# A change to a kernel

A Trainium2 kernel in raw Bass for eight cores. Each change is traced through the code before it is run; then its result is given, and at the end why.

## The reference

~~~python
import math
import jax, jax.numpy as jnp
from jax import lax
D_MODEL = 1024
BATCH = 4
SEQ = 8192
DEPTH = 1
MEM_LEN = 256
MIX_WIDTH = D_MODEL
ATT_WIDTH = MIX_WIDTH // 2
CONV_WIDTH = MIX_WIDTH - ATT_WIDTH
ATT_HEADS = 4
ATT_HEAD_DIM = ATT_WIDTH // ATT_HEADS
QK_DIM = ATT_HEAD_DIM // 2
QK_TOTAL = ATT_HEADS * 2 * QK_DIM
CONV_GROUPS = 4
CONV_GROUP_DIM = CONV_WIDTH // CONV_GROUPS
CONV_KERNEL = 31
IN_COLS = 2 * QK_TOTAL + ATT_WIDTH + 2 * CONV_WIDTH
MEM_HEADS = 4
MEM_HEAD_DIM = D_MODEL // MEM_HEADS
D_FF = -(-8 * D_MODEL // (3 * 256)) * 256
Q_BLOCK = 128
LN_EPS = 1e-5
DEEPNORM_ALPHA = (2 * DEPTH) ** 0.25
DEEPNORM_BETA = (8 * DEPTH) ** -0.25
def layer_norm(x, g, b):
    xf = x.astype(jnp.float32)
    mu = xf.mean(-1, keepdims=True)
    var = jnp.square(xf - mu).mean(-1, keepdims=True)
    return ((xf - mu) * lax.rsqrt(var + LN_EPS) * g.astype(jnp.float32) + b.astype(jnp.float32)).astype(x.dtype)
def rms_norm(x, g):
    xf = x.astype(jnp.float32)
    return xf * lax.rsqrt(jnp.mean(xf * xf, -1, keepdims=True) + LN_EPS) * g.astype(jnp.float32)
def alibi_slopes(n_heads):
    return jnp.exp2(-8.0 * jnp.arange(1, n_heads + 1, dtype=jnp.float32) / n_heads)
def diff_attention(q, k, v, lam, slopes):
    b, s, h, _, dk = q.shape
    nb = s // Q_BLOCK
    qb = q.reshape(b, nb, Q_BLOCK, h, 2, dk).transpose(1, 0, 2, 3, 4, 5)
    vf = v.astype(jnp.float32)
    k_pos = jnp.arange(s)
    scale = dk ** -0.5
    def block(args):
        q_blk, i = args
        q_pos = i * Q_BLOCK + jnp.arange(Q_BLOCK)
        dist = q_pos[:, None] - k_pos[None, :]
        bias = -slopes[:, None, None] * dist.astype(jnp.float32)
        logits = jnp.einsum('bqhcd,bkhcd->bhcqk', q_blk, k,
                            preferred_element_type=jnp.float32) * scale + bias[None, :, None]
        logits = jnp.where(dist[None, None, None] >= 0, logits, -jnp.inf)
        p = jax.nn.softmax(logits, axis=-1)
        a = p[:, :, 0] - lam * p[:, :, 1]
        return jnp.einsum('bhqk,bkhe->bqhe', a, vf)
    out = lax.map(block, (qb, jnp.arange(nb)))
    return out.transpose(1, 0, 2, 3, 4).reshape(b, s, h, -1)
def causal_depthwise_conv(u, w, bias):
    c = u.shape[-1]
    out = lax.conv_general_dilated(u, w[:, None, :].astype(u.dtype), window_strides=(1,),
                                   padding=((w.shape[0] - 1, 0),),
                                   dimension_numbers=('NWC', 'WIO', 'NWC'),
                                   feature_group_count=c)
    return out + bias
def setup_inputs(seed: int = 0) -> dict:
    key = jax.random.key(seed)
    ks = iter(jax.random.split(key, 40))
    def nrm(shape, scale):
        return jax.random.normal(next(ks), shape, jnp.float32) * scale
    def gain(shape):
        return 1.0 + nrm(shape, 0.02)
    L = DEPTH
    d = {}
    d["x"] = nrm((BATCH, SEQ, D_MODEL), 1.0)
    d["mem"] = nrm((BATCH, MEM_LEN, D_MODEL), 1.0)
    d["in_norm_g"] = gain((D_MODEL,))
    d["in_norm_b"] = nrm((D_MODEL,), 0.02)
    d["w_in"] = nrm((L, D_MODEL, IN_COLS), D_MODEL ** -0.5)
    d["lambda_q1"] = nrm((L, QK_DIM), 0.1)
    d["lambda_k1"] = nrm((L, QK_DIM), 0.1)
    d["lambda_q2"] = nrm((L, QK_DIM), 0.1)
    d["lambda_k2"] = nrm((L, QK_DIM), 0.1)
    d["subln_g"] = gain((L, ATT_HEAD_DIM))
    d["conv_w"] = nrm((L, CONV_KERNEL, CONV_WIDTH), CONV_KERNEL ** -0.5)
    d["conv_b"] = nrm((L, CONV_WIDTH), 0.02)
    d["conv_norm_g"] = gain((L, CONV_WIDTH))
    d["conv_norm_b"] = nrm((L, CONV_WIDTH), 0.02)
    d["w_pw"] = nrm((L, CONV_WIDTH, CONV_WIDTH), CONV_WIDTH ** -0.5)
    d["b_pw"] = nrm((L, CONV_WIDTH), 0.02)
    d["w_o"] = nrm((L, MIX_WIDTH, D_MODEL), DEEPNORM_BETA * MIX_WIDTH ** -0.5)
    d["ln1_g"] = gain((L, D_MODEL))
    d["ln1_b"] = nrm((L, D_MODEL), 0.02)
    d["w_q_mem"] = nrm((L, D_MODEL, D_MODEL), D_MODEL ** -0.5)
    d["w_kv_mem"] = nrm((L, D_MODEL, 2 * D_MODEL), D_MODEL ** -0.5)
    d["w_o_mem"] = nrm((L, D_MODEL, D_MODEL), DEEPNORM_BETA * D_MODEL ** -0.5)
    d["ln2_g"] = gain((L, D_MODEL))
    d["ln2_b"] = nrm((L, D_MODEL), 0.02)
    d["w_gate"] = nrm((L, D_MODEL, D_FF), D_MODEL ** -0.5)
    d["w_up"] = nrm((L, D_MODEL, D_FF), D_MODEL ** -0.5)
    d["w_down"] = nrm((L, D_FF, D_MODEL), DEEPNORM_BETA * D_FF ** -0.5)
    d["ln3_g"] = gain((L, D_MODEL))
    d["ln3_b"] = nrm((L, D_MODEL), 0.02)
    return d
def reference(x, mem, in_norm_g, in_norm_b, w_in, lambda_q1, lambda_k1, lambda_q2, lambda_k2,
              subln_g, conv_w, conv_b, conv_norm_g, conv_norm_b, w_pw, b_pw, w_o, ln1_g, ln1_b,
              w_q_mem, w_kv_mem, w_o_mem, ln2_g, ln2_b, w_gate, w_up, w_down, ln3_g, ln3_b):
    bsz, s, _ = x.shape
    slopes = alibi_slopes(ATT_HEADS)
    x = layer_norm(x, in_norm_g, in_norm_b)
    for l in range(DEPTH):
        lam_init = 0.8 - 0.6 * math.exp(-0.3 * l)
        proj = x @ w_in[l]
        q, k, v, c_val, c_gate = jnp.split(
            proj, [QK_TOTAL, 2 * QK_TOTAL, 2 * QK_TOTAL + ATT_WIDTH,
                   2 * QK_TOTAL + ATT_WIDTH + CONV_WIDTH], axis=-1)
        q = q.reshape(bsz, s, ATT_HEADS, 2, QK_DIM)
        k = k.reshape(bsz, s, ATT_HEADS, 2, QK_DIM)
        v = v.reshape(bsz, s, ATT_HEADS, ATT_HEAD_DIM)
        lam = (jnp.exp(jnp.sum(lambda_q1[l] * lambda_k1[l]).astype(jnp.float32))
               - jnp.exp(jnp.sum(lambda_q2[l] * lambda_k2[l]).astype(jnp.float32)) + lam_init)
        att = diff_attention(q, k, v, lam, slopes)
        att = rms_norm(att, subln_g[l]) * (1.0 - lam_init)
        att = att.reshape(bsz, s, ATT_WIDTH).astype(x.dtype)
        glu = c_val * jax.nn.sigmoid(c_gate)
        c = causal_depthwise_conv(glu, conv_w[l], conv_b[l])
        c = layer_norm(c.reshape(bsz, s, CONV_GROUPS, CONV_GROUP_DIM),
                       conv_norm_g[l].reshape(CONV_GROUPS, CONV_GROUP_DIM),
                       conv_norm_b[l].reshape(CONV_GROUPS, CONV_GROUP_DIM)).reshape(bsz, s, CONV_WIDTH)
        c = jax.nn.silu(c) @ w_pw[l] + b_pw[l]
        mix = jnp.concatenate([att, c], axis=-1) @ w_o[l]
        x = layer_norm(DEEPNORM_ALPHA * x + mix, ln1_g[l], ln1_b[l])
        qc = (x @ w_q_mem[l]).reshape(bsz, s, MEM_HEADS, MEM_HEAD_DIM)
        kc, vc = jnp.split(mem @ w_kv_mem[l], 2, axis=-1)
        kc = kc.reshape(bsz, -1, MEM_HEADS, MEM_HEAD_DIM)
        vc = vc.reshape(bsz, -1, MEM_HEADS, MEM_HEAD_DIM)
        logits = jnp.einsum('bshd,bmhd->bhsm', qc, kc,
                            preferred_element_type=jnp.float32) * (MEM_HEAD_DIM ** -0.5)
        p = jax.nn.softmax(logits, axis=-1)
        ca = jnp.einsum('bhsm,bmhd->bshd', p, vc.astype(jnp.float32)).reshape(bsz, s, D_MODEL).astype(x.dtype)
        x = layer_norm(DEEPNORM_ALPHA * x + ca @ w_o_mem[l], ln2_g[l], ln2_b[l])
        hdn = jax.nn.silu(x @ w_gate[l]) * (x @ w_up[l])
        x = layer_norm(DEEPNORM_ALPHA * x + hdn @ w_down[l], ln3_g[l], ln3_b[l])
    return x
~~~

## The kernel

This version passes the check below. Parts that the changes do not touch are left out, as marked.

~~~python
import math
from collections import namedtuple
from contextlib import ExitStack
import numpy as np
import ml_dtypes
import concourse.bass as bass
import concourse.mybir as mybir
from concourse.bass_utils import run_bass_kernel_spmd
F32 = mybir.dt.float32
BF16 = mybir.dt.bfloat16
AF = mybir.ActivationFunctionType
ALU = mybir.AluOpType
AX = mybir.AxisListType
D = 1024
SEQ = 8192
NOWN = 4096
NBLK = 64
NQT = 8
DFF = 2816
NFT = 22
MEM = 256
EPS = 1e-5
# ... lines 23 to 29 stand in the diff
C_G0, C_B0, C_G1, C_B1, C_G2, C_B2 = 0, 8, 16, 24, 32, 40
C_CB, C_CNG, C_CNB, C_BPW, C_SUB, C_CW = 48, 52, 56, 60, 64, 65
NCOLP = 192
class Sig:
# ... lines 34 to 39 left out
    def mark(self, *key):
        self.n += self.step
        self.val[key] = self.n
        return self.sem, self.step
    def at(self, *key):
        return self.sem, self.val.get(key, 0) if self.filling else self.val[key]
    def now(self):
        return self.sem, self.n
# ... lines 48 to 54 left out
    def wait_ge(self, sem, val):
        if val > self.seen.get(id(sem), 0):
            self.seen[id(sem)] = val
            self.h.wait_ge(sem, val)
class Arena:
    def __init__(self, U, nbytes):
        self.U = U
        self.nbytes = nbytes
        self.off = 0
    def mark(self):
        return self.off
    def reset(self, m):
        self.off = m
    def alloc(self, shape, dt):
        n = 1
        for s in shape[1:]:
            n *= s
        esz = 2 if dt == BF16 else 4
        size = (n * esz + 63) // 64 * 64
        assert self.off + size <= self.nbytes, ("SBUF arena overflow", self.off, size, self.nbytes)
        v = self.U[0:shape[0], self.off // 2:self.off // 2 + (n * esz) // 2]
        self.off += size
        if dt == F32:
            v = v.bitcast(F32)
        if len(shape) == 3:
            v = v.rearrange("p (a b) -> p a b", a=shape[1])
        elif len(shape) == 4:
            v = v.rearrange("p (a b c) -> p a b c", a=shape[1], b=shape[2])
        return v
UNITS = [(J, hh, G, m) for J in range(NQT) for hh in range(4) for G in range(J + 1) for m in range(8)]
# ... lines 85 to 94 left out
    for own in range(2):
# ... lines 96 to 105 left out
    for J in range(NQT):
# ... lines 107 to 128 left out
PLAN = make_plan()
PIECE_BANK = {}
# ... lines 131 to 133 left out
for _u in range(-1, NU + 1):
    for _kd, _a, _b, _p, _n in PLAN[_u]:
        if _p == 0:
            _bk = 4 + _n0 % 4 if _u < 0 else 7
            _n0 += 1
            PIECE_BANK[_kd, _a, _b] = _bk
# ... lines 140 to 145 stand in the diff
    if a is None:
        front = [("mtp", dt) for dt in range(8)] + [("kc", nt) for nt in range(8)] + [("vc", v) for v in range(4)]
        back = []
    else:
# ... lines 150 to 213 left out
    for hh in range(4):
# ... lines 215 to 296 left out
_held = {}
for _s in SCHED:
    for _bk in banks_of(_s):
# ... lines 300 to 310 stand in the diff
POOL_SIGS = ("pool_init", "pool_rs", "pool_fin", "pool_dg", "pool_cn", "pool_ln")
SIG_NAMES = DMA_SIGS + PE_SIGS + ACT_SIGS + DVE_SIGS + POOL_SIGS
Sigs = namedtuple("Sigs", SIG_NAMES)
def build_program():
    nc = bass.Bass("TRN2", target_bir_lowering=False)
    def din(name, shape, dt=F32):
        return nc.dram_tensor(name, list(shape), dt, kind="ExternalInput").ap()
    xkv = din("xkv", [SEQ, D])
# ... lines 319 to 324 left out
    w_o_mem = din("w_o_mem", [D, D])
    w_gate = din("w_gate", [D, DFF])
    w_up = din("w_up", [D, DFF])
    w_down = din("w_down", [DFF, D])
    colp_d = din("colp", [128, NCOLP])
    rowp_d = din("rowp", [8, D])
    lamv_d = din("lamv", [4, 64])
# ... lines 332 to 338 stand in the diff
    y = nc.dram_tensor("y", [NOWN, D], F32, kind="ExternalOutput").ap()
    xs_d = nc.dram_tensor("xs", [NQT, 128, 8, 512], BF16).ap()
    xh_d = nc.dram_tensor("xhs", [NQT, 128, 8, 128], BF16).ap()
# ... lines 342 to 344 left out
    with ExitStack() as st:
        ARENA_BYTES = 212800
        U = st.enter_context(nc.sbuf_tensor("U", [128, ARENA_BYTES // 2], BF16))
        AR = Arena(U, ARENA_BYTES)
        PSt = [st.enter_context(nc.psum_tensor("PS%d" % i, [128, 1024], F32)) for i in range(4)]
        REG = [PSt[i // 2][:, (i % 2) * 512:(i % 2 + 1) * 512] for i in range(8)]
        def bank_bf(bk):
            return REG[bk].bitcast(BF16)
        colp = AR.alloc([128, NCOLP], F32)
# ... lines 354 to 360 stand in the diff
        sc = AR.alloc([128, 16], F32)
        lamt = AR.alloc([128, 2, 64], F32)
        ones_bf = AR.alloc([128, 128], BF16)
        mhalf = AR.alloc([128, 4], F32)
        lnA = AR.alloc([128, NBLK, 2], F32)
        pmark = AR.mark()
        KT = [AR.alloc([128, SEQ], BF16) for hh in range(4)]
        Vt = AR.alloc([128, NBLK, 4, 129], BF16)
        QT = [AR.alloc([128, 512], BF16) for _ in range(NRING)]
# ... lines 370 to 373 left out
        xTa = AR.alloc([128, 8, 512], BF16)
        zba = AR.alloc([128, 4, D], BF16)
        Xa = [AR.alloc([128, D], F32) for _ in range(2)]
        pmark2 = AR.mark()
        Pt = [AR.alloc([128, 2, 512], BF16) for _ in range(3)]
        Osb = AR.alloc([128, 8, 129], F32)
        Osq = Osb.rearrange("p a b -> p (a b)")[:, 0:512].rearrange("p (a b) -> p a b", a=4)
        ft32 = AR.alloc([128, 4, 128], F32)
        attb = AR.alloc([128, 4, 128], BF16)
        ast = [AR.alloc([128, 512], BF16) for _ in range(2)]
        frc = AR.alloc([128, 8], F32)
        fw = AR.alloc([128, 4], F32)
        fss = AR.alloc([128, 4], F32)
# ... lines 387 to 392 stand in the diff
        AR.reset(pmark)
        Fr = [AR.alloc([128, 2048], BF16) for _ in range(NFS)]
        gbt = [[AR.alloc([128, D], F32) for _ in range(2)] for _ in range(2)]
# ... lines 396 to 420 left out
        mv = AR.alloc([128, 4, 4, 2], F32)
# ... lines 422 to 434 left out
        T = Sigs(*[Sig(st.enter_context(nc.semaphore("s_" + n)), 16 if n in DMA_SIGS else 1) for n in SIG_NAMES])
# ... lines 436 to 493 left out
        def sp_phase_b(h, w):
# ... lines 495 to 499 left out
            def load_x(ck):
                h.dma_start(out=R[ck % 2], in_=xkv[ck * 1024:ck * 1024 + 512, :].rearrange(
                    "(j p) d -> p j d", p=128)).then_inc(*(T.xin1 if ck % 2 else T.xin0).mark(ck))
# ... lines 503 to 601 left out
        def pe_phase_b(h, w, mm):
# ... lines 603 to 670 left out
            def tp(ck, li, dt):
# ... lines 672 to 786 left out
        def act_phase_b(h, w):
            for s in SCHED:
# ... lines 789 to 803 left out
                elif k == "ct":
                    m, ct = s[1:3]
                    w.wait_ge(*T.pe_ct.at(m, ct))
                    h.activation(out=siluT[:, ct, :], in_=bank_bf(6 + ct % 2)[:, 0:512], func=AF.Silu,
                                 bias=colp[:, C_CNB + ct:C_CNB + ct + 1],
                                 scale=colp[:, C_CNG + ct:C_CNG + ct + 1]).then_inc(*T.act_cn.mark(m, ct))
                elif k == "pw":
                    m = s[1]
                    for nt in range(4):
                        w.wait_ge(*T.pe_pw.at(m, nt))
                        h.activation(out=cT[:, nt, :], in_=REG[4 + nt], func=AF.Identity,
                                     bias=colp[:, C_BPW + nt:C_BPW + nt + 1], scale=1.0).then_inc(
                            *T.act_pw.mark(m, nt))
                elif k == "z" and s[3] % 2:
# ... lines 818 to 820 left out
                    h.activation(out=zb[:, tb, :], in_=R[ck % 2][:, tb, :], func=AF.Identity,
                                 bias=nmr[:, li, tb:tb + 1], scale=mv[:, li, tb, 1:2]).then_inc(
                        *T.act_ln.mark("z", ck, li, tb))
                elif k == "tp" and s[3] % 2:
# ... lines 825 to 827 left out
                    h.activation(out=(xT[:, dt, 0:512] if li == 1 else xT2[:, dt, :]),
                                 in_=bank_bf(4 + dt % 4)[:, 0:512], func=AF.Identity,
                                 bias=colp[:, b + dt:b + dt + 1], scale=colp[:, g + dt:g + dt + 1]).then_inc(
                        *T.act_tp.mark(ck, li, dt))
                elif k == "q":
                    m, nt = s[1:3]
                    w.wait_ge(*T.pe_q.at(m, nt))
                    h.activation(out=qcT[:, nt, :], in_=REG[4 + nt % 4], func=AF.Identity,
                                 scale=1.0 / 16.0).then_inc(*T.act_q.mark(m, nt))
# ... lines 837 to 869 left out
        def dve_phase_b(h, w):
# ... lines 871 to 908 left out
            for p in (0, 32):
                h.tensor_scalar(out=cbr[p:p + 1, :], in0=tg[0][p:p + 1, :], scalar1=2.0, scalar2=None,
                                op0=ALU.mult).then_inc(*T.dve_init.mark("cb1", p))
            w.wait_ge(*T.dve_init.now())
            h.scalar_tensor_tensor(out=cbr[32:33, :], in0=tg[0][32:33, :], scalar=2.0, in1=cbr[32:33, :], op0=ALU.mult,
                                   op1=ALU.subtract).then_inc(*T.dve_init.mark("cb"))
            for s in SCHED:
                k = s[0]
                if k == "mz":
                    w.wait_ge(*T.xmem.at("mem"))
# ... lines 919 to 921 left out
                elif k == "mtp":
                    w.wait_ge(*T.pe_mem.at("tp", s[1]))
                    h.tensor_copy(out=memT[:, s[1], :], in_=bank_bf(s[1] % 2)[:, 0:256]).then_inc(
                        *T.dve_mem.mark("memT", s[1]))
                elif k == "vc":
                    v = s[1]
                    w.wait_ge(*T.pe_mem.at("vc", v))
                    h.tensor_copy(out=vc[:, v % 2, (v // 2) * 512:(v // 2 + 1) * 512], in_=REG[2 + v % 2]).then_inc(
                        *T.dve_mem.mark("vc", v))
                elif k == "gluh":
                    m = s[1]
                    w.wait_ge(*T.act_glu.at(m, "h"))
                    if m:
                        w.wait_ge(*T.pe_res.at(m - 1, 1, 1, 3))
                    h.scalar_tensor_tensor(out=gluT.rearrange("p a b c -> p (a b) c")[:, :, 0:32],
                                           in0=tg[0].rearrange("p (a b) -> p a b", b=32), scalar=1.0,
                                           in1=REG[6].rearrange("p (a b) -> p a b", b=32),
                                           op0=ALU.add, op1=ALU.mult).then_inc(*T.dve_glu.mark(m, "h"))
                    if m == 0:
                        w.wait_ge(*T.dve_glu.now())
                        h.tensor_scalar(out=gluT[:, :, 0, 0:32], in0=gluT[:, :, 0, 0:32], scalar1=hmask[:, 0:1],
                                        scalar2=None, op0=ALU.mult).then_inc(*T.dve_glu.mark("done", m))
                    else:
                        T.dve_glu.val["done", m] = T.dve_glu.n
                elif k == "glu":
                    m, ct = s[1:3]
                    w.wait_ge(*T.act_glu.at(m, ct))
                    h.scalar_tensor_tensor(out=gluT[:, ct, :, 32:160],
                                           in0=tg[(ct + 1) % 2].rearrange("p (a b) -> p a b", a=4), scalar=1.0,
                                           in1=REG[4 + 2 * (ct % 2)].rearrange("p (a b) -> p a b", a=4),
                                           op0=ALU.add, op1=ALU.mult).then_inc(*T.dve_glu.mark(m, ct))
                elif k == "cn":
                    m, ct = s[1:3]
                    w.wait_ge(*T.pe_conv.at(m, ct))
                    w.wait_ge(*T.dve_cn.now())
                    for tb in range(4):
                        h.bn_stats(out=stc[:, tb, :], in_=REG[4 + ct % 2][:, tb * 128:(tb + 1) * 128]).then_inc(
                            *T.dve_cn.mark("st", m, ct, tb))
                    w.wait_ge(*T.dve_cn.now())
                    for tb in range(4):
                        t = h.bn_aggr(out=mvc[:, ct, tb, :], in_=stc[:, tb, :])
                    t.then_inc(*T.dve_cn.mark("mv", m, ct))
# ... lines 964 to 980 left out
                elif k == "z" and s[3] % 2 == 0:
# ... lines 982 to 984 left out
                    h.tensor_scalar(out=zb[:, tb, :], in0=R[ck % 2][:, tb, :], scalar1=mv[:, li, tb, 0:1],
                                    scalar2=mv[:, li, tb, 1:2], op0=ALU.subtract, op1=ALU.mult).then_inc(
                        *T.dve_ln.mark("z", ck, li, tb))
                elif k == "tp" and s[3] % 2 == 0:
# ... lines 989 to 991 left out
                    h.tensor_scalar(out=(xT[:, dt, 0:512] if li == 1 else xT2[:, dt, :]),
                                    in0=bank_bf(4 + dt % 4)[:, 0:512], scalar1=colp[:, g + dt:g + dt + 1],
                                    scalar2=colp[:, b + dt:b + dt + 1], op0=ALU.mult, op1=ALU.add).then_inc(
# ... lines 995 to 997 left out
                elif k in ("den", "pv1"):
# ... lines 999 to 1002 left out
                    h.tensor_tensor(out=caT[:, nt, :], in0=REG[6 if k == "pv1" else 7], in1=rinv,
                                    op=ALU.mult).then_inc(*T.dve_ca.mark(m, nt))
                elif k == "fgu":
                    a, ft = s[1:3]
                    w.wait_ge(*T.act_ffn.at(a, ft))
                    w.wait_ge(*T.pe_gu.at(a, ft, 1))
                    h.tensor_tensor(out=hT[:, ft, :], in0=sg[ft % 2], in1=REG[2 * (ft % 2) + 1],
                                    op=ALU.mult).then_inc(*T.dve_ffn.mark(a, ft))
# ... lines 1011 to 1020 stand in the diff
            h.dma_start(out=kones, in_=kones_d).then_inc(*T.const.mark("kones"))
            h.dma_start(out=qrows, in_=qrows_d.rearrange("p (a b) -> p a b", a=QTERM)).then_inc(
                *T.const.mark("qrows"))
            h.dma_start(out=btab, in_=btab_d).then_inc(*T.const.mark("btab"))
# ... lines 1025 to 1039 stand in the diff
                    h.dma_start(out=xh_d[k // 2].rearrange("p a (i c) -> p a i c", i=4),
                                in_=xTa.rearrange("p a (i c) -> p a i c", i=4)[:, :, :, 96:128]).then_inc(
                        *T.xsp.mark(k))
            def store_att(J, hh):
                w.wait_ge(*T.dve_ev.at("ft", J, hh))
# ... lines 1045 to 1051 stand in the diff
                    w.wait_ge(*T.pe_piece.at("q", NQT - 1, 3))
                    w.wait_ge(*T.xsp.at(2 * NQT - 1))
                    h.dma_start(out=R[1][:, 0:2, :], in_=memd.rearrange("(j p) d -> p j d", p=128)).then_inc(
                        *T.xmem.mark("mem"))
                    h.dma_start(out=xT[:, :, 0:512], in_=xs_d[0]).then_inc(*T.xtin.mark(0, 0))
                    h.dma_start(out=xT[:, :, 512:640], in_=xh_d[0]).then_inc(*T.xtin.mark(0))
                    h.dma_start(out=R[0], in_=xkv[0:512, :].rearrange("(j p) d -> p j d", p=128)).then_inc(
                        *T.xin0.mark(0))
                    w.wait_ge(*T.pe_qk.at(LAST_OF[NQT - 1, 2]))
                    w.wait_ge(*T.wcast.at("all"))
                    for i in range(NMS):
                        h.dma_start(out=Mr[i], in_=wsm_d[i]).then_inc(*MIN[i].mark(i))
                for kd, a, b, p, n in PLAN[u]:
                    if kd == "tp" and b == 7:
# ... lines 1066 to 1072 stand in the diff
            sp_phase_b(h, w)
        def pool_program(h):
            w = Waits(h)
            h.memset(mhalf, -0.5).then_inc(*T.pool_init.mark("half"))
            for wt, c0, sig in ((wk, 512, T.wk_in), (wv, 1024, T.wv_in), (wq, 0, T.wq_in)):
                h.dma_start(out=wt, in_=w_in[:, c0:c0 + 512].rearrange("(kt p) n -> p kt n", p=128)).then_inc(
                    *sig.mark("w"))
            def rstd(s):
                k, j = s // 4, s % 4
                b = 8 * (k // 2) + (0 if k % 2 else 4) + j
                w.wait_ge(*T.dve_lnA.at("mv", s))
                w.wait_ge(*T.pool_rs.now())
                h.tensor_scalar(out=vtmp[:, 0:1], in0=lnA[:, b, 1:2], scalar1=EPS, scalar2=1.0, op0=ALU.add,
                                op1=ALU.mult).then_inc(*T.pool_rs.mark("v", s))
                w.wait_ge(*T.pool_rs.now())
                h.tensor_tensor(out=lnA[:, b, 1:2], in0=vtmp[:, 0:1], in1=mhalf[:, 0:1], op=ALU.pow).then_inc(
                    *T.pool_rs.mark(s))
            def fin(J, hh):
                w.wait_ge(*T.dve_fin.at("ss", J, hh))
                w.wait_ge(*T.pool_fin.now())
                h.tensor_tensor(out=fg[:, 0, :], in0=frc[:, 0:8:2], in1=frc[:, 0:8:2], op=ALU.mult).then_inc(
                    *T.pool_fin.mark("a", J, hh))
                w.wait_ge(*T.pool_fin.now())
                h.tensor_tensor(out=fg[:, 1, :], in0=fg[:, 0, :], in1=fss, op=ALU.mult).then_inc(
                    *T.pool_fin.mark("b", J, hh))
                w.wait_ge(*T.pool_fin.now())
                h.tensor_scalar(out=fg[:, 0, :], in0=fg[:, 1, :], scalar1=1.0 / 128.0, scalar2=EPS, op0=ALU.mult,
                                op1=ALU.add).then_inc(*T.pool_fin.mark("c", J, hh))
                w.wait_ge(*T.pool_fin.now())
                h.tensor_tensor(out=fg[:, 1, :], in0=fg[:, 0, :], in1=mhalf, op=ALU.pow).then_inc(
                    *T.pool_fin.mark("d", J, hh))
                w.wait_ge(*T.pool_fin.now())
                h.tensor_tensor(out=fg[:, 2, :], in0=fg[:, 1, :], in1=frc[:, 0:8:2], op=ALU.mult).then_inc(
                    *T.pool_fin.mark(J, hh))
            def cast(i):
                if i < NM:
                    nm, _, n = MSLABS[i]
                    dst = wsm_d[i]
                else:
                    nm, _, n = FSLABS[i - NM]
                    dst = wsf_d[i - NM]
                if nm in ("val", "gate", "qm", "fg", "fu"):
# ... lines 1115 to 1127 left out
            w.wait_ge(*T.pool_init.now())
            for s in range(4):
                rstd(s)
            for u in range(-1, NU + 2):
# ... lines 1132 to 1138 left out
                if u == LAST_OF[NQT - 1, 1] + 8:
                    w.wait_ge(*T.pe_qk.at(LAST_OF[NQT - 1, 1]))
# ... lines 1141 to 1149 left out
        def pe_program(h):
            w = Waits(h)
            def mm(out, lhsT, rhs, start, stop):
                return h.matmul(out, lhsT=lhsT, rhs=rhs, start=start, stop=stop, skip_group_check=True)
            def piece(kd, a, b, p, n):
                bk = PIECE_BANK[kd, a, b]
                if p == 0:
                    bank_free(w, (kd, a, b))
                if kd == "tp":
                    for j in range(4):
                        w.wait_ge(*T.dve_lnA.at("z", 4 * a + j))
                        t = h.transpose(out=bank_bf(bk)[:, j * 128:(j + 1) * 128],
                                        in_=zba[:, j, b * 128:(b + 1) * 128], identity=ident)
                elif kd == "ft":
                    w.wait_ge(*T.dve_fin.at("b", a, b))
                    for i in range(4):
# ... lines 1166 to 1172 stand in the diff
                            t = mm(REG[bk], xTa[:, dt, b * 128:(b + 1) * 128], wv[:, dt, :], dt == 0, dt == 7)
                        else:
                            wt = wk if kd == "k" else wq
                            t = mm(REG[bk], wt[:, dt, b * 128:(b + 1) * 128], xTa[:, dt, :], dt == 0, dt == 7)
                if p == n - 1:
                    t.then_inc(*T.pe_piece.mark(kd, a, b))
            def qk(u):
                J, hh, G, m = UNITS[u]
# ... lines 1181 to 1200 stand in the diff
                t.then_inc(*T.pe_qk.mark(u))
# ... lines 1202 to 1208 stand in the diff
                for i in range(i0, 4):
                    for c in range(2):
                        a = 2 * i + c
# ... lines 1212 to 1214 left out
                        last = G == J and m == 2 * i + 1
                        t = mm(Oacc[a], Pt[u % 3][:, c, i * 128:(i + 1) * 128], Vt[:, kb, hh, :],
                               first and a % 3 == 0, last)
                t.then_inc(*T.pe_pv.mark(u))
# ... lines 1219 to 1225 stand in the diff
                if u + 2 < NU:
                    qk(u + 2)
                pv(u)
                for kd, a, b, p, n in PLAN[u]:
                    piece(kd, a, b, p, n)
            for kd, a, b, p, n in PLAN[NU]:
# ... lines 1232 to 1237 stand in the diff
            w.wait_ge(*T.const.at("all"))
            for i in range(2):
                h.tensor_tensor(out=lamt[:, i, :], in0=lamv[:, 2 * i, :], in1=lamv[:, 2 * i + 1, :],
                                op=ALU.mult).then_inc(*T.dve_init.mark("lamt", i))
            w.wait_ge(*T.dve_init.now())
            h.reduce_sum(out=sc[:, 1:3], in_=lamt, axis=AX.X).then_inc(*T.dve_init.mark("lsum"))
            w.wait_ge(*T.act_init.at("lamexp"))
            h.tensor_tensor(out=sc[:, 5:6], in0=sc[:, 4:5], in1=sc[:, 3:4], op=ALU.subtract).then_inc(
                *T.dve_init.mark("lam0"))
            w.wait_ge(*T.dve_init.now())
            h.tensor_scalar(out=sc[:, 5:6], in0=sc[:, 5:6], scalar1=-LAM_INIT, scalar2=None, op0=ALU.add).then_inc(
# ... lines 1249 to 1272 stand in the diff
                w.wait_ge(*T.pe_piece.at(kd, a, b))
                if kd == "tp":
                    if a:
                        w.wait_ge(*T.xsp.at(a - 1))
                    t = h.tensor_scalar(out=xTa[:, b, :], in0=bank_bf(bk)[:, 0:512],
                                        scalar1=colp[:, C_G0 + b:C_G0 + b + 1], scalar2=colp[:, C_B0 + b:C_B0 + b + 1],
                                        op0=ALU.mult, op1=ALU.add)
                elif kd == "k":
                    c0 = first_block(a) * 128
                    t = h.tensor_copy(out=KT[b][:, c0:c0 + 512], in_=REG[bk])
                elif kd == "v":
                    t = h.tensor_copy(out=Vt[:, first_block(a) + b, :, 1:129],
                                      in_=REG[bk].rearrange("p (a b) -> p a b", a=4))
                elif kd == "q":
                    f = 4 * a + b
                    if f >= NRING:
                        w.wait_ge(*T.pe_qk.at(LAST_OF[(f - NRING) // 4, (f - NRING) % 4]))
                    t = h.tensor_scalar(out=QT[f % NRING], in0=REG[bk], scalar1=0.125, scalar2=None, op0=ALU.mult)
                else:
                    f = 4 * a + b
                    w.wait_ge(*T.dve_init.at("subln"))
                    if f >= 2:
                        w.wait_ge(*(T.at1 if f % 2 else T.at0).at(f - 2))
                    t = h.tensor_scalar(out=ast[f % 2], in0=bank_bf(bk)[:, 0:512], scalar1=sc[:, 6:7], scalar2=None,
                                        op0=ALU.mult)
                t.then_inc(*T.dve_ev.mark(kd, a, b))
            def fill(u):
# ... lines 1300 to 1306 stand in the diff
                            ln_stats(s)
                        elif b == 1:
                            ln_stats(s + 1)
                            ln_apply(s)
                        elif b == 2:
                            ln_apply(s + 1)
# ... lines 1313 to 1318 left out
            def copy_out(u):
                J, hh, G, m = UNITS[u]
# ... lines 1321 to 1324 left out
                w.wait_ge(*T.dve_fin.now())
                w.wait_ge(*T.pe_pv.at(u))
                h.tensor_copy(out=Osb[:, a0:a1, :],
                              in_=REG[4 + bi][:, 0:(a1 - a0) * 129].rearrange("p (a b) -> p a b", b=129)).then_inc(
                    *T.dve_oc.mark(4 * J + hh, bi))
            def combine(J, hh):
                w.wait_ge(*T.dve_oc.now())
                h.reciprocal(out=frc, in_=Osb[:, :, 0]).then_inc(*T.dve_fin.mark("r", J, hh))
                w.wait_ge(*T.dve_init.at("subln"))
                w.wait_ge(*T.dve_fin.now())
                h.scalar_tensor_tensor(out=fw, in0=frc[:, 1:8:2], scalar=sc[:, 5:6], in1=Osb[:, 0:8:2, 0],
                                       op0=ALU.mult, op1=ALU.mult).then_inc(*T.dve_fin.mark("w", J, hh))
                w.wait_ge(*T.dve_fin.now())
                for i in range(4):
                    h.scalar_tensor_tensor(out=ft32[:, i, :], in0=Osb[:, 2 * i + 1, 1:129], scalar=fw[:, i:i + 1],
                                           in1=Osb[:, 2 * i, 1:129], op0=ALU.mult, op1=ALU.add).then_inc(
                        *T.dve_fin.mark("t", J, hh, i))
            def squares(J, hh):
                w.wait_ge(*T.dve_fin.now())
                h.tensor_tensor(out=Osq, in0=ft32, in1=ft32, op=ALU.mult).then_inc(*T.dve_fin.mark("sq", J, hh))
                w.wait_ge(*T.dve_fin.now())
                h.reduce_sum(out=fss, in_=Osq, axis=AX.X).then_inc(*T.dve_fin.mark("ss", J, hh))
            def scale(J, hh):
                w.wait_ge(*T.pool_fin.at(J, hh))
                if (J, hh) != (0, 0):
                    w.wait_ge(*T.pe_piece.at("ft", *((J, hh - 1) if hh else (J - 1, 3))))
                for i in range(4):
# ... lines 1352 to 1364 stand in the diff
                for J, hh in fin_at(u, 1):
                    combine(J, hh)
                for J, hh in fin_at(u, 2):
                    squares(J, hh)
                for J, hh in fin_at(u, 3):
                    scale(J, hh)
                if u < NU:
                    fill(u)
                    copy_out(u)
            fill(NU)
        def act_phase_a(h, w):
# ... lines 1376 to 1381 stand in the diff
                bcol = hh * NBT + (64 + J if (G, m) == (0, 0) else 8 * (G - J) + m + BT_OFF)
                w.wait_ge(*T.pe_qk.at(u))
                if u >= 3:
                    w.wait_ge(*T.pe_pv.at(u - 3))
# ... lines 1386 to 1391 stand in the diff
            act_phase_b(h, w)
        def dve_program(h):
            w = Waits(h)
# ... lines 1395 to 1398 left out
        for sig in T:
# ... lines 1400 to 1419 left out
def _consts(parity):
    bf = ml_dtypes.bfloat16
    ident = np.eye(128, dtype=np.float32).astype(bf)
    kp = np.arange(128)[:, None]
# ... lines 1424 to 1439 stand in the diff
            bt[:, h, 64 + J] = bt[:, h, BT_OFF - 8 * J] if parity else NEG
    hmask = np.full((128, 1), 0.0 if parity == 0 else 1.0, np.float32)
    return dict(ident=ident, dmask=dmask, kones=kones.astype(bf), qrows=qrows.reshape(128, -1).astype(bf),
                btab=bt.reshape(128, -1), hmask=hmask)
def kernel(x, mem, in_norm_g, in_norm_b, w_in, lambda_q1, lambda_k1, lambda_q2, lambda_k2,
# ... lines 1445 to 1451 left out
    colp = np.zeros((128, NCOLP), f32)
# ... lines 1453 to 1468 left out
    shared = dict(
# ... lines 1470 to 1475 left out
        colp=colp, rowp=np.ascontiguousarray(rowp), cbrow=np.asarray(conv_b[0], f32).reshape(1, 512), lamv=np.ascontiguousarray(lamv))
    in_maps = []
    for core in range(8):
        b, par = core // 2, core % 2
        xb = x[b].reshape(NBLK, 128, D)
# ... lines 1481 to 1487 left out
        m.update(xkv=xp.reshape(SEQ, D),
                 mem=np.ascontiguousarray(mem[b]))
# ... lines 1490 to 1501 left out
~~~

## The check

Each version is built for the chip and then run in the instruction-level simulator with its race detector on. The run must end, and the outputs must be finite and agree with the reference within bounds. A version can fail by a data race, a semaphore race, a deadlock, NaN or inf, wrong values, a read of memory that it has not written, or a refusal by the build. The simulator fills memory that was never written with NaN and refuses most reads of bytes that still belong to an earlier tile.

## Change 1, to the kernel above

~~~diff
--- before.py
+++ after.py
@@ -23,7 +23,7 @@
 ALPHA = 2.0 ** 0.25
 LAM_INIT = 0.2
 SLOPES = [2.0 ** (-2.0 * (h + 1)) for h in range(4)]
-QTERM = 2
+QTERM = 1
 NEG = -30000.0
 BT_OFF = 56
 NBT = 72
@@ -140,6 +140,14 @@
             PIECE_PREV[_kd, _a, _b] = _last.get(_bk)
             _last[_bk] = (_kd, _a, _b)
 NRING = 6
+def by_act(kd, a, b):
+    if kd == "q":
+        return a == 0 and b % 2 == 1
+    if kd == "tp":
+        return a < 4 and b % 2 == 1
+    if kd in ("k", "v"):
+        return b % 2 == 1 if a < 2 else a < 6
+    return False
 def iteration(it):
     m = it if it < NQT else None
     a = it - 1 if it else None
@@ -300,11 +308,11 @@
         BANK_PREV[_s, _bk] = _held.get(_bk)
         _held[_bk] = _s
 NDG = 62
-DMA_SIGS = ("const", "wk_in", "wv_in", "wq_in", "x0", "x1", "xsp", "at0", "at1", "xmem", "xin0", "xin1", "xtin", "atin",
+DMA_SIGS = ("const", "wk_in", "wv_in", "wq_in", "x0", "x1", "xp0", "xp1", "xp2", "xp3", "xp4", "xp5", "xp6", "xp7", "xsp", "at0", "at1", "xmem", "xin0", "xin1", "xtin", "atin",
             "wcast", "kvin", "cbin", "m0", "m1", "m2", "m3", "f0", "f1", "f2", "f3", "g0", "g1", "out")
 PE_SIGS = ("pe_piece", "pe_qk", "pe_pv", "pe_mem", "pe_tp", "pe_glu", "pe_conv", "pe_ct", "pe_pw", "pe_res", "pe_half",
            "pe_fd", "pe_q", "pe_ca", "pe_gu")
-ACT_SIGS = ("act_init", "act_p", "act_mem", "act_ln", "act_tp", "act_glu", "act_cn", "act_pw", "act_q", "act_pc",
+ACT_SIGS = ("act_init", "act_ev", "act_p", "act_mem", "act_ln", "act_tp", "act_glu", "act_cn", "act_pw", "act_q", "act_pc",
             "act_ca", "act_ffn")
 DVE_SIGS = ("dve_init", "dve_lnA", "dve_ev", "dve_oc", "dve_fin", "dve_mem", "dve_ln", "dve_tp", "dve_r3", "dve_glu",
             "dve_cn", "dve_res", "dve_ca", "dve_ffn")
@@ -332,7 +340,7 @@
     ident_d = din("ident", [128, 128], BF16)
     dmask_d = din("dmask", [128, 128], BF16)
     kones_d = din("kones", [128, 128], BF16)
-    qrows_d = din("qrows", [128, QTERM * 512], BF16)
+    qrows_d = din("qrows", [128, QTERM * 384], BF16)
     btab_d = din("btab", [128, 4 * NBT])
     hmask_d = din("hmask", [128, 1])
     cbrow_d = din("cbrow", [1, 512])
@@ -354,7 +362,7 @@
         ident = AR.alloc([128, 128], BF16)
         dmask = AR.alloc([128, 128], BF16)
         kones = AR.alloc([128, 128], BF16)
-        qrows = AR.alloc([128, QTERM, 512], BF16)
+        qrows = AR.alloc([128, QTERM, 384], BF16)
         btab = AR.alloc([128, 4 * NBT], F32)
         hmask = AR.alloc([128, 1], F32)
         lamv = AR.alloc([128, 4, 64], F32)
@@ -387,6 +395,7 @@
         fg = AR.alloc([128, 4, 4], F32)
         sttA = AR.alloc([128, 2, 2, 6], F32)
         vtmp = AR.alloc([128, 2], F32)
+        Xp = [KT[i // 2][:, 4096 + (i % 2) * 2048:4096 + (i % 2 + 1) * 2048].bitcast(F32) for i in range(8)]
         Oacc = [REG[4 + a // 3][:, (a % 3) * 129:(a % 3) * 129 + 129] for a in range(8)]
         AR.reset(pmark)
         kvw = AR.alloc([128, 8, 2048], BF16)
@@ -1011,10 +1020,25 @@
         def bank_free(w, key):
             prev = PIECE_PREV[key]
             if prev is not None:
-                w.wait_ge(*T.dve_ev.at(*prev))
+                w.wait_ge(*copied(*prev))
+        def copied(kd, a, b):
+            return (T.act_ev if by_act(kd, a, b) else T.dve_ev).at(kd, a, b)
+        XP = (T.xp0, T.xp1, T.xp2, T.xp3, T.xp4, T.xp5, T.xp6, T.xp7)
+        def x_in(s):
+            if s < 8:
+                return Xp[s], XP[s]
+            return Xa[s % 2], (T.x1 if s % 2 else T.x0)
         LASTU = NU - 1
         def sp_program(h):
             w = Waits(h)
+            def load_x(s):
+                k = s // 4
+                b = 8 * (k // 2) + (0 if k % 2 else 4) + s % 4
+                if s >= 10:
+                    w.wait_ge(*T.dve_lnA.at("z", s - 2))
+                h.dma_start(out=x_in(s)[0], in_=xkv[b * 128:(b + 1) * 128, :]).then_inc(*x_in(s)[1].mark(s))
+            for s in range(4):
+                load_x(s)
             h.dma_start(out=colp, in_=colp_d).then_inc(*T.const.mark("colp"))
             h.dma_start(out=ident, in_=ident_d).then_inc(*T.const.mark("ident"))
             h.dma_start(out=dmask, in_=dmask_d).then_inc(*T.const.mark("dmask"))
@@ -1025,15 +1049,9 @@
             h.dma_start(out=hmask, in_=hmask_d).then_inc(*T.const.mark("hmask"))
             h.dma_start(out=lamv, in_=bass.AP(lamv_d.tensor, 0, [[0, 128], [64, 4], [1, 64]])).then_inc(
                 *T.const.mark("all"))
-            def load_x(s):
-                k = s // 4
-                b = 8 * (k // 2) + (0 if k % 2 else 4) + s % 4
-                if s >= 2:
-                    w.wait_ge(*T.dve_lnA.at("z", s - 2))
-                h.dma_start(out=Xa[s % 2], in_=xkv[b * 128:(b + 1) * 128, :]).then_inc(
-                    *(T.x1 if s % 2 else T.x0).mark(s))
             def spill(k):
-                w.wait_ge(*T.dve_ev.at("tp", k, 7))
+                w.wait_ge(*copied("tp", k, 6))
+                w.wait_ge(*copied("tp", k, 7))
                 if k % 2:
                     h.dma_start(out=xs_d[k // 2], in_=xTa).then_inc(*T.xsp.mark(k))
                 else:
@@ -1045,7 +1063,7 @@
                 f = 4 * J + hh
                 h.dma_start(out=at_d[hh, :, J * 512:(J + 1) * 512], in_=ast[f % 2]).then_inc(
                     *(T.at1 if f % 2 else T.at0).mark(f))
-            for s in range(6):
+            for s in range(4, 10):
                 load_x(s)
             for u in range(-1, NU + 1):
                 if u == LAST_OF[NQT - 1, 2] + 1:
@@ -1066,7 +1084,7 @@
                         spill(a)
                     elif p == n - 1 and (kd == "k" and b or kd == "v" and b == 0):
                         s = 4 * (a + 1) + (b + 1 if kd == "k" else 5)
-                        if s < 8 * NQT:
+                        if 10 <= s < 8 * NQT:
                             load_x(s)
                     elif kd == "ft":
                         store_att(a, b)
@@ -1166,7 +1184,8 @@
                         t = h.transpose(out=bank_bf(bk)[:, i * 128:(i + 1) * 128], in_=attb[:, i, :], identity=ident)
                 else:
                     k = 2 * a + 1 if kd == "q" else a
-                    w.wait_ge(*T.dve_ev.at("tp", k, 7))
+                    w.wait_ge(*copied("tp", k, 6))
+                    w.wait_ge(*copied("tp", k, 7))
                     w.wait_ge(*{"k": T.wk_in, "v": T.wv_in, "q": T.wq_in}[kd].at("w"))
                     for dt in range(8 * p // n, 8 * (p + 1) // n):
                         if kd == "v":
@@ -1181,20 +1200,21 @@
                 kb = key_block(G, m)
                 own = m % 2 if G == J else 0
                 q0 = (m // 2) * 128 if G == J else 0
-                w.wait_ge(*T.dve_ev.at("q", J, hh))
-                w.wait_ge(*T.dve_ev.at("k", 2 * G + m % 2, hh))
+                w.wait_ge(*copied("q", J, hh))
+                w.wait_ge(*copied("k", 2 * G + m % 2, hh))
                 if u >= 2:
                     w.wait_ge(*T.act_p.at(u - 2))
                 Qs = QT[(4 * J + hh) % NRING]
-                last = not own and hh >= QTERM
+                shift = hh < QTERM and q0 < 384
+                last = not own and not shift
                 for c in range(2):
                     t = mm(PSt[u % 2][:, c * 512 + q0:(c + 1) * 512],
                            KT[hh][c * 64:(c + 1) * 64, kb * 128:(kb + 1) * 128], Qs[c * 64:(c + 1) * 64, q0:512],
                            True, last)
-                if hh < QTERM:
+                if shift:
                     for c in range(2):
-                        t = mm(PSt[u % 2][:, c * 512 + q0:(c + 1) * 512], kones[c * 64:(c + 1) * 64, :],
-                               qrows[c * 64:(c + 1) * 64, hh, q0:512], False, not own)
+                        t = mm(PSt[u % 2][:, c * 512 + q0:c * 512 + 384], kones[c * 64:(c + 1) * 64, :],
+                               qrows[c * 64:(c + 1) * 64, hh, q0:384], False, not own)
                 if own:
                     for c in range(2):
                         t = mm(PSt[u % 2][:, c * 512 + q0:c * 512 + q0 + 128], ident, dmask, False, True)
@@ -1202,7 +1222,7 @@
             def pv(u):
                 J, hh, G, m = UNITS[u]
                 kb = key_block(G, m)
-                w.wait_ge(*T.dve_ev.at("v", 2 * G + m % 2, m // 2))
+                w.wait_ge(*copied("v", 2 * G + m % 2, m // 2))
                 w.wait_ge(*T.act_p.at(u))
                 f = 4 * J + hh
                 i0 = m // 2 if G == J else 0
@@ -1219,7 +1239,8 @@
             w.wait_ge(*T.const.at("all"))
             for kd, a, b, p, n in PLAN[-1]:
                 piece(kd, a, b, p, n)
-            w.wait_ge(*T.dve_ev.at("q", 0, 3))
+            w.wait_ge(*copied("q", 0, 2))
+            w.wait_ge(*copied("q", 0, 3))
             qk(0)
             qk(1)
             for u in range(NU):
@@ -1232,6 +1253,20 @@
                 piece(kd, a, b, p, n)
             pe_phase_b(h, w, mm)
         def dve_phase_a(h, w):
+            def first_block(k):
+                return 8 * (k // 2) + (0 if k % 2 else 4)
+            def ln_stats(s):
+                b = first_block(s // 4) + s % 4
+                xb, sig = x_in(s)
+                w.wait_ge(*sig.at(s))
+                w.wait_ge(*T.dve_lnA.now())
+                for half in range(2):
+                    h.bn_stats(out=sttA[:, s % 2, half, :], in_=xb[:, half * 512:(half + 1) * 512]).then_inc(
+                        *T.dve_lnA.mark("st", s, half))
+                w.wait_ge(*T.dve_lnA.now())
+                h.bn_aggr(out=lnA[:, b, :], in_=sttA[:, s % 2, :, :]).then_inc(*T.dve_lnA.mark("mv", s))
+            for s in range(4):
+                ln_stats(s)
             h.memset(sc[:, 0:1], EPS).then_inc(*T.dve_init.mark("eps"))
             h.memset(ones_bf, 1.0).then_inc(*T.dve_init.mark("ones"))
             h.memset(Vt[:, :, :, 0:1], 1.0).then_inc(*T.dve_init.mark("vone"))
@@ -1249,24 +1284,13 @@
                 *T.dve_init.mark("lam"))
             h.tensor_scalar(out=sc[:, 6:7], in0=colp[:, C_SUB:C_SUB + 1], scalar1=1.0 - LAM_INIT, scalar2=None,
                             op0=ALU.mult).then_inc(*T.dve_init.mark("subln"))
-            def first_block(k):
-                return 8 * (k // 2) + (0 if k % 2 else 4)
-            def ln_stats(s):
-                b = first_block(s // 4) + s % 4
-                w.wait_ge(*(T.x1 if s % 2 else T.x0).at(s))
-                w.wait_ge(*T.dve_lnA.now())
-                for half in range(2):
-                    h.bn_stats(out=sttA[:, s % 2, half, :], in_=Xa[s % 2][:, half * 512:(half + 1) * 512]).then_inc(
-                        *T.dve_lnA.mark("st", s, half))
-                w.wait_ge(*T.dve_lnA.now())
-                h.bn_aggr(out=lnA[:, b, :], in_=sttA[:, s % 2, :, :]).then_inc(*T.dve_lnA.mark("mv", s))
             def ln_apply(s):
                 k, j = s // 4, s % 4
                 b = first_block(k) + j
                 w.wait_ge(*T.pool_rs.at(s))
                 if k:
                     w.wait_ge(*T.pe_piece.at("tp", k - 1, 7))
-                h.tensor_scalar(out=zba[:, j, :], in0=Xa[s % 2], scalar1=lnA[:, b, 0:1], scalar2=lnA[:, b, 1:2],
+                h.tensor_scalar(out=zba[:, j, :], in0=x_in(s)[0], scalar1=lnA[:, b, 0:1], scalar2=lnA[:, b, 1:2],
                                 op0=ALU.subtract, op1=ALU.mult).then_inc(*T.dve_lnA.mark("z", s))
             def evac(kd, a, b):
                 bk = PIECE_BANK[kd, a, b]
@@ -1300,7 +1324,8 @@
                 for kd, a, b, p, n in PLAN[u]:
                     if p < n - 1:
                         continue
-                    evac(kd, a, b)
+                    if not by_act(kd, a, b):
+                        evac(kd, a, b)
                     if a + 1 < 2 * NQT and kd == "k":
                         s = 4 * (a + 1)
                         if b == 0:
@@ -1352,13 +1377,7 @@
                     t = h.tensor_scalar(out=attb[:, i, :], in0=ft32[:, i, :], scalar1=fg[:, 2, i:i + 1], scalar2=None,
                                         op0=ALU.mult)
                 t.then_inc(*T.dve_fin.mark("b", J, hh))
-            for s in (0, 1):
-                ln_stats(s)
-            for s in (0, 1):
-                ln_apply(s)
-            for s in (2, 3):
-                ln_stats(s)
-            for s in (2, 3):
+            for s in range(4):
                 ln_apply(s)
             fill(-1)
             for u in range(NU + 4):
@@ -1376,6 +1395,27 @@
             w.wait_ge(*T.dve_init.at("lsum"))
             h.activation(out=sc[:, 3:5], in_=sc[:, 1:3], func=AF.Exp).then_inc(*T.act_init.mark("lamexp"))
             w.wait_ge(*T.const.at("all"))
+            def copies(u):
+                for kd, a, b, p, n in PLAN[u]:
+                    if p < n - 1 or not by_act(kd, a, b):
+                        continue
+                    bk = PIECE_BANK[kd, a, b]
+                    w.wait_ge(*T.pe_piece.at(kd, a, b))
+                    if kd == "tp":
+                        if a:
+                            w.wait_ge(*T.xsp.at(a - 1))
+                        t = h.activation(out=xTa[:, b, :], in_=bank_bf(bk)[:, 0:512], func=AF.Identity,
+                                         bias=colp[:, C_B0 + b:C_B0 + b + 1], scale=colp[:, C_G0 + b:C_G0 + b + 1])
+                    elif kd == "k":
+                        c0 = (8 * (a // 2) + (0 if a % 2 else 4)) * 128
+                        t = h.activation(out=KT[b][:, c0:c0 + 512], in_=REG[bk], func=AF.Copy)
+                    elif kd == "v":
+                        t = h.activation(out=Vt[:, 8 * (a // 2) + (0 if a % 2 else 4) + b, :, 1:129],
+                                         in_=REG[bk].rearrange("p (a b) -> p a b", a=4), func=AF.Copy)
+                    else:
+                        t = h.activation(out=QT[(4 * a + b) % NRING], in_=REG[bk], func=AF.Copy, scale=0.125)
+                    t.then_inc(*T.act_ev.mark(kd, a, b))
+            copies(-1)
             for u in range(NU):
                 J, hh, G, m = UNITS[u]
                 q0 = (m // 2) * 128 if G == J else 0
@@ -1386,6 +1426,8 @@
                 h.activation(out=Pt[u % 3][:, :, q0:512],
                              in_=PSt[u % 2].rearrange("p (a b) -> p a b", a=2)[:, :, q0:512],
                              func=AF.Exp, bias=btab[:, bcol:bcol + 1], scale=1.0).then_inc(*T.act_p.mark(u))
+                if u:
+                    copies(u - 1)
         def act_program(h):
             w = Waits(h)
             act_phase_a(h, w)
@@ -1424,16 +1466,15 @@
     qp = np.arange(128)[None, :]
     dmask = np.where(kp <= qp, 0.0, NEG).astype(np.float32).astype(bf)
     kones = np.zeros((128, 128), np.float32)
-    kones[[0, 1, 64, 65], :] = 1.0
-    col = np.arange(512)
-    qrows = np.zeros((128, QTERM, 512), np.float32)
+    kones[[0, 64], :] = 1.0
+    col = np.arange(384)
+    qrows = np.zeros((128, QTERM, 384), np.float32)
     for h in range(QTERM):
         for c in (0, 64):
-            qrows[c, h, :] = -SLOPES[h] * 128.0 * (2 * (col // 128) + 1)
-            qrows[c + 1, h, :] = -SLOPES[h] * (col % 128)
+            qrows[c, h, :] = SLOPES[h] * 256.0 * (3 - col // 128)
     bt = np.zeros((128, 4, NBT), np.float32)
     for h in range(4):
-        ref = 0.0 if h < QTERM else SLOPES[h] * 1023.0
+        ref = SLOPES[h] * 1023.0
         for r in range(-BT_OFF, 8):
             bt[:, h, r + BT_OFF] = SLOPES[h] * (128.0 * r + np.arange(128)) - ref
         for J in range(NQT):
~~~

### Trace

1. The diff, hunk by hunk.
- `QTERM` goes from 2 to 1.
- `by_act` assigns some evacuations to ScalarE.
- New DMA signals `xp0`..`xp7` and a new `act_ev`.
- `qrows` shrinks to 384 columns.
- `Xp[0..7]` are fp32 views in columns 4096..8191 of `KT[0..3]`.
- `bank_free` and all readers use `copied`.
- `x_in` sends s<8 to `Xp` and the rest to `Xa`; `load_x` moves up and its wait starts at s=10.
- `spill`, q/k/v pieces, `qk`, `pv` and the start of PE wait through `copied`.
- `qk` adds the shift only for head 0 and columns below 384.
- `ln_stats` for s 0..3 moves to the head of VectorE's program.
- `copies(-1)` and `copies(u - 1)` join ScalarE.
- `_consts` gets new `kones`, `qrows` and `ref`.

2. `Xp` space and life. Each `Xp[i]` is 2048 bf16 columns, which is 1024 fp32, matching one x row. Two fit in columns 4096..8191 of one `KT`, so eight use all four. Does a key copy overwrite one early? The k copy writes `c0 = first_block(a) * 128`, and c0 reaches 4096 only at block 32, which is a=8. That copy is on VectorE (`a < 6` bounds ScalarE's), the engine that read `Xp` in `ln_apply` of s≤7. Many `dve_lnA.now()` waits come between. Closed.

3. Loads. s=0..9 issue with no wait into ten distinct buffers. `xp0`..`xp7` reach 16 once each; `x0` gets its first 16 from s=8. In the plan, a=0 gives s=6..9, which `10 <= s` skips. a=1 gives 10..13; s=10 waits for `z` of 8, the last reader of `Xa[0]`. A middle trip, a=5, gives 26..29. At a=15, s starts at 66 and `s < 8 * NQT` stops it. No s is lost or doubled.

4. Statistics. `ln_stats(2)` reuses `sttA[:, 0]`; before it stands `w.wait_ge(*T.dve_lnA.now())`, which includes `mv` of 0 and 1. `ln_apply` waits for `pool_rs`, and GpSimd's `rstd` needs only `dve_lnA` and its own `mhalf`. Nothing there waits back on the later VectorE code.

5. Does the split leave a missing order? `spill` and the pieces wait for b=6 (VectorE) and b=7 (ScalarE while a<4). Each engine's queue is strict FIFO, so the two cover all eight slices. For q(0,·), b=2 and b=3 do the same. `xTa` on ScalarE has the same `xsp` wait and the `pe_piece` wait as on VectorE. `pv` for a ScalarE copy no longer waits on VectorE for the `Vt` ones column. However, PE has already waited for `copied("q", 0, 2)`, a VectorE copy issued after the memset. The order of `PLAN[-1]` is left out, so whether q is last in it cannot be read here.

6. Could ScalarE's copies deadlock? ScalarE does exp(u), then `copies(u - 1)`. PE's trip u does `qk(u+2)`, `pv(u)`, then pieces of u. A second piece in u on bank 7 may wait for the first, copied after exp(u+1). That needs `pe_qk` of u+1, issued in trip u-1, and `pv(u-2)`, also past. At u=0 exp(0) follows `copies(-1)`, whose pieces PE issues before `qk(0)`. No cycle in these lines.

7. Operands. ScalarE reads PSUM and writes bf16 SBUF, with a per-partition bias and scale for `Identity` or an immediate for `Copy`. Both fit what the Trainium skill's page "ScalarE: Activation LUTs" states for an ACTIVATE. `QT[1]` and `QT[3]` are first uses, so no ring wait is missing.

8. Head 0 shift. For own sub-block i, query p sits at 128(2i+1)+p, as the removed `qrows` shows. With the new term, its own key (r=2i+1, kp=p) gets 0.25·(128(2i+1)+p−1023+256(3−i)) = 0.25·(p−127). That lies in −31.75..0. At i=3 the term is zero, so dropping columns 384..511 is right. The denominator stays above about 1e-14, and the reciprocal's square near 1e28 fits fp32. Also, 64·(3−i) is exact in bf16. Head 0 holds.

9. Head 1 lost its row when `QTERM` became 1. `shift` is now false for hh=1 and `ref = SLOPES[h] * 1023.0` = 63.94. Is the range still safe? A per-query constant cancels in softmax, but the code between must carry it. For i=0, the own key gets (128+p−1023)/16: −55.9 at p=0 and −48.0 at p=127. Causality leaves no larger bias. exp gives about 5e-25 at p=0. Summing earlier keys gives a factor near 1/(1−e^(−1/16)) ≈ 16.5, times about e^0.5 for unit-variance logits, so near 27. The denominator is about 1.4e-23. That is representable in bf16 `Pt` and in fp32 PSUM, so attention itself does not fail there.

10. Following that denominator. `h.reciprocal(out=frc, in_=Osb[:, :, 0])` gives about 7e22. GpSimd's `fin` then does `out=fg[:, 0, :], in0=frc[:, 0:8:2], in1=frc[:, 0:8:2], op=ALU.mult`: 5e45, above fp32's 3.4e38, so inf. Meanwhile `Osq` squares `ft32`, whose entries are near 1e-23; 1e-46 is below fp32's smallest subnormal, so `fss` is 0. The next line, `in0=fg[:, 0, :], in1=fss`, is inf times 0, NaN. `pow` and the product with `frc` keep NaN, and `attb` multiplies it into the tile that is transposed and spilled.

11. How wide is it? At p=127 of i=0 the denominator is about 4e-20 and frc² about 6e38, still inf. For i=1 the own-key bias is at lowest −39.9: frc near 1e16, square 1e32, finite. Heads 2 and 3 have biases down to −14 and −3.5 and are unaffected. In the passing version head 1 had the exact per-query row, so frc was near 1. The overflow hits sub-block 0 of head 1 in every J on every core, first at J=0, hh=1.

12. Weighing. The synchronisation and aliasing read as closed, apart from the unseen plan order. The overflow follows from the constants and printed arithmetic on every schedule, and nothing clamps `frc`. Inf should appear in `fg` at the first `fin(0, 1)`, followed by NaN in the outputs.

Verdict before the run: it produces NaN or inf (chance of passing: 4 in 100).

### Result

The version produced NaN or inf.

~~~text
NonfiniteError: U has 128 nonfinite elements, 25%
~~~

## Trying a fix

Steps 9 to 11 found this. The squares of `frc[:, 0:8:2]` land in `fg[:, 0, :]`, 128 by 4 values in `U`. Sub-block 0 of head 1 overflows on every partition: 128 elements, 25%. The repair recentres head 1's `ref` and keeps `QTERM = 1`.

~~~diff
--- before.py
+++ after.py
@@ -1475,5 +1475,5 @@
     bt = np.zeros((128, 4, NBT), np.float32)
     for h in range(4):
-        ref = SLOPES[h] * 1023.0
+        ref = SLOPES[h] * (576.0 if h == 1 else 1023.0)
         for r in range(-BT_OFF, 8):
             bt[:, h, r + BT_OFF] = SLOPES[h] * (128.0 * r + np.arange(128)) - ref
~~~

Softmax cancels `ref`. With 36 in place of 63.94, head 1's own-key bias runs from -28 to 27.94. Denominators near 1e-12 to 4e13 leave `frc` squared and `fss` finite and normal in fp32, even with logits of 7 either way. Heads 0, 2 and 3 keep their range. No buffer or wait changes. The remaining risk is a fault in the copy split, which the early stop may have hidden. Chance of passing: 86 in 100.

The patched version passed the check.

The run confirms the range repair and, in the simulator, the copy split; it was not run on a chip. The patch cures the fault and keeps the change whole, with no order added. It gives up only margin: head 1's denominators now spread to both sides of 1, and `fin` still squares `frc`. Normalising `ft32` by `frc` before `squares`, and dropping both products with `frc` from `fin`, should also mend it, for any constant that keeps the exponentials, the denominator and `frc` finite and clear of underflow.

## Why change 1 failed

The deciding rule is fp32 range, from the code: a constant that softmax cancels must still survive each intermediate until the division, and `fin` squares the reciprocal before `fss` brings it back. Head 1's entry in `qrows` protected these lines before. The Trainium skill's page "GPSIMD Engine Reference" says that ordinary elementwise work there computes in fp32, so a chip would likely be harmed too (not run).

The trace in hindsight. The verdict before the run was right, and by the real cause: steps 9 and 10 decided it.

Step 1 is too wide in "all readers": `store_att` still waits on `T.dve_ev` for `ft`, which `by_act` never gives to ScalarE, so nothing is lost.

Step 2 is false in "block 32, which is a=8": `first_block(8)` is 36, so a=8 writes from column 4608, and block 32 belongs to a=9. Its closing still holds.

Step 11 is false in "frc near 1": by step 9's own factor of 27, a deep row had about 0.04.

Step 10's zero `fss` holds for low rows only. At p=127 `ft32` is nearer 1e-20 and its square is a nonzero subnormal. That row gives inf at the next multiply rather than NaN, and `pow` then turns it into 0, a wrong but finite value.

Step 5 left open the unprinted order of `PLAN[-1]`; the patched version keeps those waits and passed.

To carry over. When a per-row softmax shift is replaced by a constant, bound the smallest and the largest denominator per head. Carry the reciprocal through every later square and product in fp32 until normalisation, not just through the exponent.
